# A change to a kernel

A Trainium2 kernel in raw Bass. Each change is traced through the code before it is run; then its result is given, and at the end why.

## The inputs

From the reference program:

~~~python
D_MODEL = 2048
BATCH = 1
SEQ = 256
DEPTH = 2
HEAD_DIM = 128
N_Q_HEADS = 8
N_KV_HEADS = 2
GQA_GROUP = N_Q_HEADS // N_KV_HEADS
N_MEM_HEADS = 4
MEM_TOKENS = 256
SGU_GROUPS = 4
SGU_CHUNK = 128
Q_BLOCK = 128
GRID_W = 64
ROPE_THETA = 10000.0
N_BRANCH = 3
EPS = 1e-6
D_FF = -(-8 * D_MODEL // (3 * 256)) * 256
SGU_WIDTH = SGU_GROUPS * HEAD_DIM
Q_WIDTH = N_Q_HEADS * HEAD_DIM
KV_WIDTH = N_KV_HEADS * HEAD_DIM
MEM_WIDTH = N_MEM_HEADS * HEAD_DIM
GATE_WIDTH = N_BRANCH * D_MODEL
IN_WIDTH = 2 * SGU_WIDTH + Q_WIDTH + 2 * KV_WIDTH + MEM_WIDTH + GATE_WIDTH
SPLIT_IDX = [2 * SGU_WIDTH,
             2 * SGU_WIDTH + Q_WIDTH,
             2 * SGU_WIDTH + Q_WIDTH + KV_WIDTH,
             2 * SGU_WIDTH + Q_WIDTH + 2 * KV_WIDTH,
             2 * SGU_WIDTH + Q_WIDTH + 2 * KV_WIDTH + MEM_WIDTH]
kernel_name = "hybrid_gated_sgu_gqa_memxattn_encoder"
_drawn_inputs = setup_inputs
def setup_inputs(seed: int = 0) -> dict:
    key = jax.random.key(seed)
    ks = jax.random.split(key, 24)
    f32 = jnp.float32
    def nrm(k, shape, fan_in):
        return jax.random.normal(k, shape, f32) * (fan_in ** -0.5)
    def gain(k, shape):
        return 1.0 + 0.05 * jax.random.normal(k, shape, f32)
    L = DEPTH
    return {
        "x": jax.random.normal(ks[0], (BATCH, SEQ, D_MODEL), f32),
        "mem": jax.random.normal(ks[1], (BATCH, MEM_TOKENS, D_MODEL), f32),
        "norm_mix": gain(ks[2], (L, D_MODEL)),
        "w_in": nrm(ks[3], (L, D_MODEL, IN_WIDTH), D_MODEL),
        "gate_b": 0.01 * jax.random.normal(ks[4], (L, N_BRANCH, D_MODEL), f32),
        "sgu_norm": gain(ks[5], (L, HEAD_DIM)),
        "sgu_w": nrm(ks[6], (L, SGU_GROUPS, SGU_CHUNK, SGU_CHUNK), SGU_CHUNK),
        "sgu_b": 1.0 + 0.05 * jax.random.normal(ks[7], (L, SGU_GROUPS, SGU_CHUNK), f32),
        "q_norm": gain(ks[8], (L, HEAD_DIM)),
        "k_norm": gain(ks[9], (L, HEAD_DIM)),
        "mem_norm": gain(ks[10], (L, D_MODEL)),
        "w_mem_kv": nrm(ks[11], (L, D_MODEL, 2 * MEM_WIDTH), D_MODEL),
        "mq_norm": gain(ks[12], (L, HEAD_DIM)),
        "mk_norm": gain(ks[13], (L, HEAD_DIM)),
        "w_br_sgu": nrm(ks[14], (L, SGU_WIDTH, D_MODEL), SGU_WIDTH),
        "w_br_attn": nrm(ks[15], (L, Q_WIDTH, D_MODEL), Q_WIDTH),
        "w_br_mem": nrm(ks[16], (L, MEM_WIDTH, D_MODEL), MEM_WIDTH),
        "w_out": nrm(ks[17], (L, D_MODEL, D_MODEL), D_MODEL),
        "norm_ffn": gain(ks[18], (L, D_MODEL)),
        "w_gate_up": nrm(ks[19], (L, D_MODEL, 2 * D_FF), D_MODEL),
        "w_down": nrm(ks[20], (L, D_FF, D_MODEL), D_FF),
    }
def setup_inputs(seed=0):
    import zlib
    import numpy as np
    out = dict(_drawn_inputs(seed))
    spreads = {}
    factors = {'gate_b': 8.0,
     'q_norm': 8.0,
     'k_norm': 8.0,
     'mem_norm': 8.0,
     'mq_norm': 8.0,
     'mk_norm': 8.0}
    for name, (base, spread) in spreads.items():
        noise = np.random.default_rng([zlib.crc32(name.encode()), seed]).standard_normal(out[name].shape)
        drawn = base * np.exp(spread * noise) if base else spread * noise
        out[name] = __import__('jax').numpy.asarray(drawn.astype(out[name].dtype))
    for name, factor in factors.items():
        out[name] = (out[name] * factor).astype(out[name].dtype)
    return out
~~~

## The kernel

This version passes the check below. Parts that the changes do not touch are left out, as marked.

~~~python
from contextlib import ExitStack
import numpy as np
import concourse.bass as bass
from concourse import mybir
F32 = mybir.dt.float32
F32R = mybir.dt.float32r
I32 = mybir.dt.int32
ALU = mybir.AluOpType
ACT = mybir.ActivationFunctionType
AX_X = mybir.AxisListType.X
P = 128
DEPTH = 2
D = 2048
SEQ = 256
TB = SEQ // P
HD = 128
N_Q, N_KV, N_MEM = 8, 2, 4
# ... lines 18 to 26 left out
COLS = 512
KT = D // P
UNIT_KT = 4
HALF_KT = 2
UNIT = UNIT_KT * COLS
HALF = HALF_KT * COLS
NC = D // COLS
FULL = KT // HALF_KT
RAW_SLOTS = 4
# ... lines 36 to 40 left out
SQ = 32
QUADS = P // SQ
MEMROW_UNIT, XT_UNIT, X_UNIT = RAW_SLOTS + 2, RAW_SLOTS + 3, 3 * RAW_SLOTS
TR_Y0 = 6 + NC
PARTS = ((0, PART), (PART, PART), (2 * PART, LAST))
# ... lines 46 to 82 left out
FFN_ACC = {name: (2, 0, 1)[i % 3] for i, name in enumerate(FFN_ORDER)}
LAST_ACC = FFN_ACC[len(PARTS) - 1, NC - 1]
V_MEM, V_MIX, V_FFN, V_MQ, V_MK, V_SGUB = 0, KT, 2 * KT, 3 * KT, 3 * KT + 1, 3 * KT + 2
# ... lines 86 to 89 left out
    def add(self, name, k=1):
        self.n[name] = self.n.get(name, 0) + k
    def at(self, name, more=0, times=1):
        return self.n.get(name, 0) * times + more
def trunk(nc, weights, x_in, xT_in, mem_in, memT_in, vecs_in, gains_in, sguT_in, rope_in, bias_in, out):
    with ExitStack() as ctx:
        def sb(name, shape, dt=F32):
            return ctx.enter_context(nc.sbuf_tensor(name, shape, dt))
# ... lines 98 to 103 left out
        w_lo = sb("w_lo", [P, SPLIT_SLOTS, HALF], F32R)
        a_hi = sb("a_hi", [P, KT, SEQ], F32R)
        a_lo = sb("a_lo", [P, KT, SEQ], F32R)
        b_hi = sb("b_hi", [P, KT, SEQ], F32R)
        b_lo = sb("b_lo", [P, KT, SEQ], F32R)
        x = sb("x", [P, TB, D])
        y = sb("y", [P, TB * D])
        rows = sb("rows", [P, 6, TB, COLS])
        mem_v = sb("mem_v", [P, TB, COLS])
        mem_kT = sb("mem_kT", [P, N_MEM, SEQ])
        mem_qT = sb("mem_qT", [P, N_MEM, SEQ])
        kT = sb("kT", [P, N_KV, SEQ])
# ... lines 116 to 122 stand in the diff
        stats = sb("stats", [P, 112])
        R_U, R_V, R_KV, R_MQ, R_Q = 0, 1, 2, 3, 4
        R_MK, R_TMP = R_Q, R_Q + 1
        y_rows = y[:, :].rearrange("p (t n) -> p t n", t=TB)
        xT = x[:, :, :].rearrange("p t d -> p (t d)").rearrange("p (k s) -> p k s", k=KT)
        memT = y[:, :].rearrange("p (k s) -> p k s", k=KT)
        mem_rows = rows[:, 0:4, :, :].rearrange("p a t n -> p (a t n)").rearrange("p (t n) -> p t n", t=TB)
        v_rows = rows[:, R_KV, :, N_KV * HD:COLS]
        sguT = qT[:, 0:2, :].rearrange("p a b -> p (a b)")
        gains = qT[:, 2:4, :].rearrange("p a b -> p (a b)")[:, 0:3 * HD]
        rs_mem, rs_x, rs_ffn = stats[:, 0:2], stats[:, 2:4], stats[:, 4:6]
        ss_mem, ss_x, ss_sum = stats[:, 6:8], stats[:, 8:10], stats[:, 10:12]
        ss_ffn = stats[:, 12:20].rearrange("p (t c) -> p t c", t=TB)
        ss, rs, newton, guess = stats[:, 20:28], stats[:, 28:36], stats[:, 36:44], stats[:, 44:52]
# ... lines 137 to 143 left out
        tr = psum("tr", [P, 4, SEQ])
# ... lines 145 to 148 left out
        hi_ready, lo_ready, half_used = sem("hi_ready"), sem("lo_ready"), sem("half_used")
        taken = [sem(f"taken{i}") for i in range(3)]
        tr_done, tr_free = sem("tr_done"), sem("tr_free")
        op_hi = sem("op_hi")
        mem_ready, head_ready = sem("mem_ready"), sem("head_ready")
        rows_ready = sem("rows_ready")
        sig_ready = sem("sig_ready")
        sgu_done, sums_done, rs_ready = sem("sgu_done"), sem("sums_done"), sem("rs_ready")
        mem_loaded = [sem(f"mem_loaded{s}") for s in range(FULL)]
# ... lines 158 to 177 left out
        def columns(c):
            return slice(c * COLS, (c + 1) * COLS) if isinstance(c, int) else bass.ds(c * COLS, COLS)
        def kts(j):
            return slice(4 * j, 4 * j + 4) if isinstance(j, int) else bass.ds(j * 4, 4)
        block = ctx.enter_context(nc.Block())
        @block.sync
        def _(sp):
            stream = weights.rearrange("l u p n -> (l u) p n")
            def load_memory(s):
                kt = slice(s * HALF_KT, (s + 1) * HALF_KT)
                sp.dma_start(memT[:, kt, :], memT_in[:, kt, :]).then_inc(mem_loaded[s], 16)
            def load_unit(u):
                s = u % RAW_SLOTS
# ... lines 191 to 204 stand in the diff
                if u == XT_UNIT:
                    sp.dma_start(xT, xT_in).then_inc(xT_loaded, 16)
                if u == X_UNIT:
                    sp.wait_ge(h_ready, NC)
                    sp.dma_start(x[:, :, :], x_in.rearrange("b (t p) d -> p (b t) d", p=P)).then_inc(x_loaded, 16)
                if u == MEM_UNIT:
                    sp.wait_ge(tr_done, TR_Y0)
                    for s in range(FULL):
                        load_memory(s)
                load_unit(u)
            out_rows = out.rearrange("b (t p) d -> p (b t) d", p=P)
            for c in range(NC - 1):
                sp.wait_ge(x_final, c + 1)
                sp.dma_start(out_rows[:, :, columns(c)], x[:, :, columns(c)]).then_inc(stored, 16)
            for t in range(TB):
                sp.wait_ge(x_final, NC + t)
                sp.dma_start(out_rows[:, t, columns(NC - 1)], x[:, t, columns(NC - 1)]).then_inc(stored, 16)
            sp.wait_ge(stored, 16 * (NC - 1 + TB))
        @block.gpsimd
        def _(pool):
# ... lines 225 to 236 left out
            def scale_head(a):
                pool.wait_ge(inv_ready, n.at("head", 1))
                pool.tensor_tensor(prob(a), prob(a), inv[:, a % 2, :].unsqueeze(2).to_broadcast([P, TB, SEQ]),
                                   ALU.mult).then_inc(prob_ready, 1)
                n.add("head")
            pool.wait_ge(half_used, FULL)
            pool.sem_inc(load_step, 1)
            pool.dma_start(rope[:, :, :, :], rope_in).then_inc(rope_loaded, 16)
            for layer in range(DEPTH):
                pool.wait_ge(scored, n.at("head", 1))
                pool.sem_inc(load_step, 1)
                pool.dma_start(sguT, sguT_in[layer]).then_inc(layer_loaded, 16)
                pool.dma_start(gains, gains_in[layer].to_broadcast([P, 3 * HD])).then_inc(layer_loaded, 16)
# ... lines 250 to 258 left out
        def _(pe):
# ... lines 260 to 284 left out
            def chunk(acc_i, hi, lo, halves=FULL, kt=0, first=0, upto=None, need=()):
                if first == 0:
                    pe.wait_ge(taken[acc_i], n.at(f"acc{acc_i}", 1))
                    n.add(f"acc{acc_i}")
                for h in range(first, halves if upto is None else upto):
                    if h in need:
                        pe.wait_ge(tr_free, n.at("tr", 1 - need[h]))
                    half(acc_i, hi, lo, kt + h * HALF_KT, h == 0, h == halves - 1)
            def transposes(src, blocks=4):
                pe.wait_ge(tr_free, n.at("tr", 1))
                for b in range(blocks):
                    for t in range(TB):
                        tp = pe.transpose(tr[:, b, t * P:(t + 1) * P], src(b, t), ident[:, :])
                tp.then_inc(tr_done, 1)
                n.add("tr")
            def rows_at(r):
                return lambda b, t: rows[:, r, t, b * HD:(b + 1) * HD]
            def x_at(c):
                return lambda b, t: x[:, t, c * COLS + b * P:c * COLS + (b + 1) * P]
            def y_at(c):
                return lambda b, t: y_rows[:, t, c * COLS + b * P:c * COLS + (b + 1) * P]
            def wait_rows():
                n.add("rows")
                pe.wait_ge(rows_ready, n.at("rows"))
            def wait_taken(acc_i):
                pe.wait_ge(taken[acc_i], n.at(f"acc{acc_i}", 1))
# ... lines 311 to 322 left out
            def head_turn(a):
                pe.wait_ge(prob_ready, n.at("turned", 1))
                if a == 0:
                    pe.wait_ge(tr_free, n.at("tr", 1))
# ... lines 327 to 334 left out
            def head_values(a):
# ... lines 336 to 338 left out
                for k in range(TB):
                    if a < N_MEM:
                        v_ = mem_v[:, k, a * HD:(a + 1) * HD]
                    else:
                        kv = (a - N_MEM) // GROUP
                        v_ = v_rows[:, k, kv * HD:(kv + 1) * HD]
# ... lines 345 to 351 left out
            for layer in range(DEPTH):
                A, B = roles[layer]
                for h in range(FULL):
                    n.add("mem")
# ... lines 356 to 382 stand in the diff
                    mm = pe.matmul(acc[2][:, g // 2, g % 2 * SEQ:(g % 2 + 1) * SEQ],
                                   sguT[:, g * P:(g + 1) * P], rows[:, R_V, :, g * HD:(g + 1) * HD],
                                   start=True, stop=True)
                mm.then_inc(sgu_done, 1)
                chunk(0, *A, first=6)
                chunk(1, *A, upto=1)
                wait_rows()
                transposes(rows_at(R_U))
                chunk(1, *A, first=1)
                chunk(0, *A, upto=2)
# ... lines 393 to 414 left out
                chunk(0, *A, upto=FULL - 1)
                pe.wait_ge(head_ready, n.at("valued"))
                pe.wait_ge(exp_done, n.at("head"))
                chunk(0, *A, first=FULL - 1)
                for _ in range(NC - 1):
                    chunk(1, *A)
                    chunk(0, *B, halves=2)
                    chunk(1, *B, halves=2, kt=4)
                    chunk(2, *B, halves=4, kt=8)
                    chunk(0, *A)
# ... lines 425 to 433 stand in the diff
                chunk(2, *B, halves=4, kt=8, first=2)
                chunk(0, *B, upto=3, need={0: 2, 2: 1})
                wait_rows()
# ... lines 437 to 446 stand in the diff
                transposes(x_at(NC - 1))
                chunk(first, *A, first=2, need={2: 2, 4: 1, 6: 0})
                for p, (j0, groups) in enumerate(PARTS):
                    for j in range(j0, j0 + groups):
                        chunk(FFN_ACC["b", j], *A)
                        n.add("tr")
                        if j + 1 < ACT_GROUPS:
                            chunk(FFN_ACC["a", j + 1], *A)
                    acc_of = [FFN_ACC[p, c] for c in range(NC)]
                    if groups == PART:
                        chunk(acc_of[0], *B, need={0: 1, 6: 0})
                        for c in range(1, NC):
                            chunk(acc_of[c], *B)
                    else:
                        halves = 2 * groups
                        chunk(acc_of[0], *B, halves=halves, upto=halves - 2, need={0: 1})
                        chunk(acc_of[1], *B, halves=halves, upto=halves - 2)
                        chunk(acc_of[0], *B, halves=halves, first=halves - 2, need={halves - 2: 0})
                        chunk(acc_of[1], *B, halves=halves, first=halves - 2)
                        for c in range(2, NC):
                            chunk(acc_of[c], *B, halves=halves)
        @block.scalar
# ... lines 469 to 474 stand in the diff
                    slot, part = h // 2 % RAW_SLOTS, h % 2
                    if part == 0:
                        act.wait_ge(raw_loaded[slot], 16 * (h // (2 * RAW_SLOTS) + 1))
                    elif h < 2 * RAW_SLOTS:
                        act.wait_ge(second_loaded[slot], 16)
                    if h >= SPLIT_SLOTS:
                        act.wait_ge(half_used, h - SPLIT_SLOTS + 1)
                    act.activation(w_hi[:, h % SPLIT_SLOTS, :], raw[:, slot, part * HALF:(part + 1) * HALF],
                                   ACT.Copy).then_inc(hi_ready, 1)
                    n.add("half")
            def chunk_done(lead):
                act.wait_ge(half_used, n.at("half", -lead))
            def wait_tr():
                n.add("tr")
                act.wait_ge(tr_done, n.at("tr"))
            def op_gain(hi, kt0, gain):
                wait_tr()
                for k in range(kt0, kt0 + 4):
                    last = act.activation(hi[:, k, :], tr[:, k - kt0, :], ACT.Copy,
                                          scale=vecs_all[:, layer, gain + k:gain + k + 1])
                last.then_inc(op_hi, 1)
# ... lines 496 to 500 left out
            def op_mem(of, s):
                act.wait_ge(mem_loaded[s], 16 * (of + 1))
# ... lines 503 to 506 left out
            def op_plain(hi):
                wait_tr()
                act.activation(hi, tr[:, :, :], ACT.Copy).then_inc(op_hi, 1)
            def turn_out(dst, scale=1.0, blocks=4):
                wait_tr()
                act.activation(dst, tr[:, 0:blocks, :], ACT.Copy, scale=scale).then_inc(tr_free, 1)
            def take_out(acc_i, r, func):
# ... lines 514 to 516 left out
                last.then_inc(taken[acc_i], 1)
                n.add(f"acc{acc_i}")
            def wait_taken(acc_i):
                n.add(f"acc{acc_i}")
                act.wait_ge(taken[acc_i], n.at(f"acc{acc_i}", 1))
# ... lines 522 to 544 left out
            for layer in range(DEPTH):
                (h_hi, h_lo), (m_hi, m_lo) = roles[layer]
                if layer == 0:
# ... lines 548 to 552 left out
                    act.wait_ge(mem_loaded[0], 16)
                    for kt in range(HALF_KT):
                        act.activation(b_hi[:, kt, :], memT[:, kt, :], ACT.Copy,
                                       scale=vecs_all[:, 0, V_MEM + kt:V_MEM + kt + 1]).then_inc(op_hi, 1)
# ... lines 557 to 566 left out
                    row_sums(mem_rows, 1, ss_mem).then_inc(sums_done, 1)
# ... lines 568 to 576 left out
                    act.wait_ge(x_loaded, 16)
                    act.wait_ge(sums_done, 1)
                    row_sums(x, 0, ss_x)
                    split(1)
# ... lines 581 to 616 stand in the diff
                split(5)
                op_plain(m_hi[:, 0:SGU_G, :])
                split(3)
                n.add("acc1")
                split(6)
                turn_out(kT[:, :, :], blocks=N_KV)
                split(2)
                turn_out(mem_qT[:, :, :], vecs_all[:, layer, V_MQ:V_MQ + 1])
# ... lines 625 to 643 left out
                def gates(c):
# ... lines 645 to 651 left out
                    act.activation(rows[:, R_V, :, :], rows[:, R_V, :, :], ACT.Sigmoid).then_inc(sig_ready, 1)
# ... lines 653 to 668 left out
                def x_ready(c):
                    split(5)
                    wait_taken(c % 2)
                    for t in range(TB):
# ... lines 673 to 681 stand in the diff
                    split(4)
                    chunk_done(4)
                    for t in range(TB):
                        last = act.activation(rows[:, R_U, t, :], acc[FFN_ACC["a", j]][:, t, :], ACT.Sigmoid,
                                              scale=rs_ffn[:, t:t + 1])
                    last.then_inc(sig_ready, 1)
                    split(4)
                act.wait_ge(rs_ready, n.at("layer", 2, 2))
# ... lines 690 to 710 left out
        def _(dve):
# ... lines 712 to 715 left out
            def split(halves):
                for _ in range(halves):
                    h = n.n.get("half", 0)
                    slot, part = h // 2 % RAW_SLOTS, h % 2
                    dve.wait_ge(hi_ready, n.at("half", 1))
                    dve.tensor_tensor(w_lo[:, h % SPLIT_SLOTS, :], raw[:, slot, part * HALF:(part + 1) * HALF],
                                      w_hi[:, h % SPLIT_SLOTS, :].bitcast(F32), ALU.subtract).then_inc(lo_ready, 1)
                    n.add("half")
            def chunk_done(lead=4):
                dve.wait_ge(half_used, n.at("half", -lead))
# ... lines 726 to 728 left out
            def op_gain(hi, lo, kt0, gain):
                wait_hi()
                for k in range(kt0, kt0 + 4):
                    last = dve.scalar_tensor_tensor(out=lo[:, k, :], in0=tr[:, k - kt0, :],
                                                    scalar=vecs_all[:, layer, gain + k:gain + k + 1],
                                                    in1=hi[:, k, :].bitcast(F32), op0=ALU.mult, op1=ALU.subtract)
                last.then_inc(tr_free, 1)
            def op_first(kt0):
                wait_hi()
                for k in range(kt0, kt0 + 4):
                    last = dve.scalar_tensor_tensor(out=a_lo[:, k, :], in0=xT[:, k, :],
                                                    scalar=vecs_all[:, 0, V_MIX + k:V_MIX + k + 1],
                                                    in1=a_hi[:, k, :].bitcast(F32), op0=ALU.mult, op1=ALU.subtract)
                last.then_inc(h_ready, 1)
            def op_mem(of, s):
                wait_hi()
                hi, lo = roles[of][1]
                for kt in range(s * HALF_KT, (s + 1) * HALF_KT):
                    last = dve.scalar_tensor_tensor(out=lo[:, kt, :], in0=memT[:, kt, :],
# ... lines 748 to 759 stand in the diff
                                  ).then_inc(tr_free, 1)
            def rsqrt(out_, sums, width, times=None):
                m = out_.shape[-1]
                v, g, b = newton[:, 0:m], out_, guess[:, 0:m]
                dve.tensor_scalar(v, sums, 1.0 / width, EPS, ALU.mult, ALU.add)
                dve.drain()
                dve.tensor_scalar(b.bitcast(I32), v.bitcast(I32), 1, None, ALU.logical_shift_right)
                dve.drain()
                dve.tensor_scalar(g.bitcast(I32), b.bitcast(I32), -1.0, SEED, ALU.mult, ALU.add)
                for _ in range(3):
                    dve.drain()
                    dve.scalar_tensor_tensor(out=b, in0=g, scalar=-0.5, in1=g, op0=ALU.mult, op1=ALU.mult)
                    dve.drain()
                    dve.tensor_tensor(b, b, v, ALU.mult)
                    dve.drain()
                    last = dve.scalar_tensor_tensor(out=g, in0=b, scalar=1.5, in1=g, op0=ALU.add, op1=ALU.mult)
                if times is not None:
                    dve.drain()
                    last = dve.tensor_scalar(g, g, times, None, ALU.mult)
                return last
            def by_head(r, heads=4):
                return rows[:, r, :, 0:heads * HD].rearrange("p t (h d) -> p t h d", h=heads)
            def head_sums(r, tmp, heads=4):
                dve.tensor_tensor(by_head(tmp, heads), by_head(r, heads), by_head(r, heads), ALU.mult)
                dve.drain()
                dve.tensor_reduce(ss[:, 0:TB * heads].rearrange("p (t h) -> p t h", h=heads), by_head(tmp, heads),
                                  AX_X, ALU.add)
                dve.drain()
            def head_norm(r, heads=4):
                by = rs[:, 0:TB * heads].rearrange("p (t h) -> p t h", h=heads).unsqueeze(3)
                return dve.tensor_tensor(by_head(r, heads), by_head(r, heads),
                                         by.to_broadcast([P, TB, heads, HD]), ALU.mult)
            def rotate(r, tmp, tmp2, which, heads, blocks=range(TB)):
                for t in blocks:
                    src = rows[:, r, t, 0:heads * HD]
                    dst = rows[:, tmp2, t, 0:heads * HD].rearrange("p (h a f i) -> p h a f i", h=heads, a=2, f=2)
# ... lines 796 to 803 stand in the diff
                                          ALU.mult)
                dve.drain()
                for t in blocks:
                    last = dve.tensor_tensor(rows[:, r, t, 0:heads * HD], rows[:, tmp, t, 0:heads * HD],
                                             rows[:, tmp2, t, 0:heads * HD], ALU.add)
                return last
            def take_scaled(acc_i, dst, factor):
                chunk_done()
                for t in range(TB):
                    last = dve.tensor_scalar(dst[:, t, :], acc[acc_i][:, t, :], factor[:, t:t + 1], None, ALU.mult)
                last.then_inc(taken[acc_i], 1)
                n.add(f"acc{acc_i}")
            def take_gate(acc_i, dst, k, lead=4):
# ... lines 817 to 822 left out
                last.then_inc(taken[acc_i], 1)
                dve.drain().then_inc(bias_used, 1)
                n.add(f"acc{acc_i}")
                n.add(f"bias{k % 2}")
            def take_x(acc_i, c):
                xc = x[:, :, columns(c)]
                last = dve.tensor_tensor(xc, acc[acc_i][:, :, :], xc, ALU.add)
                n.add(f"acc{acc_i}")
                return last
            def wait_taken(acc_i):
                n.add(f"acc{acc_i}")
                dve.wait_ge(taken[acc_i], n.at(f"acc{acc_i}", 1))
            def head_max(a):
# ... lines 836 to 838 left out
                dve.drain()
# ... lines 840 to 849 left out
                dve.tensor_tensor(m_lo[:, head_kt(a), :], oT_ps[:, a % 2, :], m_hi[:, head_kt(a), :].bitcast(F32),
                                  ALU.subtract).then_inc(head_ready, 1)
            def turn_tables():
                dve.wait_ge(rope_loaded, 16)
# ... lines 854 to 864 stand in the diff
            for layer in range(DEPTH):
                (h_hi, h_lo), (m_hi, m_lo) = roles[layer]
                if layer == 0:
                    dve.wait_ge(first_hi, 1)
# ... lines 869 to 871 left out
                    for kt, done in ((0, first_op), (1, mem_ready)):
                        wait_hi()
                        dve.scalar_tensor_tensor(out=b_lo[:, kt, :], in0=memT[:, kt, :],
                                                 scalar=vecs_all[:, 0, V_MEM + kt:V_MEM + kt + 1],
# ... lines 876 to 886 left out
                    dve.wait_ge(sums_done, n.at("sums"))
# ... lines 888 to 897 left out
                    take_scaled(1, mem_v[:, :, :], rs_mem)
                    split(1)
                    take_scaled(0, rows[:, R_MK, :, :], rs_mem)
                    dve.drain()
# ... lines 902 to 955 stand in the diff
                rsqrt(rs[:, 0:8], ss[:, 0:8], HD)
                dve.drain()
                split(1)
                for t in range(TB):
                    for g in range(SGU_G):
                        v_ = rows[:, R_V, t, g * HD:(g + 1) * HD]
                        last = dve.scalar_tensor_tensor(out=v_, in0=v_, scalar=rs[:, 4 * t + g:4 * t + g + 1],
                                                        in1=gains[:, 0:HD], op0=ALU.mult, op1=ALU.mult)
                last.then_inc(rows_ready, 1)
                split(1)
                split(2)
                dve.wait_ge(sgu_done, n.at("layer", 1))
                for g in range(SGU_G):
                    u_ = rows[:, R_U, :, g * HD:(g + 1) * HD]
                    sp_ = acc[2][:, g // 2, g % 2 * SEQ:(g % 2 + 1) * SEQ].rearrange("p (t d) -> p t d", t=TB)
# ... lines 971 to 976 stand in the diff
                split(1)
                op_plain(slice(0, SGU_G))
                head_sums(R_KV, R_V, N_KV)
                split(1)
                rsqrt(rs[:, 0:TB * N_KV], ss[:, 0:TB * N_KV], HD)
                dve.drain()
                head_norm(R_KV, N_KV)
                dve.drain()
                split(1)
                rotate(R_KV, R_V, R_Q, 2, N_KV).then_inc(rows_ready, 1)
# ... lines 987 to 989 left out
                dve.drain()
# ... lines 991 to 1001 left out
                rotate(R_Q, R_V, R_TMP, 0, 4).then_inc(rows_ready, 1)
                split(1)
                for s in range((NC + 1) * FULL):
# ... lines 1005 to 1010 left out
                    if s == 6:
                        rotate(R_Q + 1, R_V, R_Q, 0, 4).then_inc(rows_ready, 1)
                    if s >= FULL + 3 and s % FULL == 3:
                        c = s // FULL - 1
                        take_gate(c % 2, y_rows[:, :, columns(c)], c)
# ... lines 1016 to 1021 left out
                def wait_sig():
                    n.add("sig")
                    dve.wait_ge(sig_ready, n.at("sig"))
                def gates(c):
# ... lines 1026 to 1032 stand in the diff
                    dve.tensor_tensor(yc, yc, acc[0][:, :, :], ALU.mult).then_inc(taken[0], 1)
                    n.add("acc0")
                def branch(acc_i, r, c):
                    yc = y_rows[:, :, columns(c)]
                    dve.tensor_tensor(rows[:, r, :, :], rows[:, r, :, :], acc[acc_i][:, :, :], ALU.mult
                                      ).then_inc(taken[acc_i], 1)
                    n.add(f"acc{acc_i}")
                    dve.drain()
                    return dve.tensor_tensor(yc, yc, rows[:, r, :, :], ALU.add)
                for c in range(NC - 1):
# ... lines 1043 to 1046 left out
                    split(4)
                    chunk_done()
                    branch(2, R_U, c).then_inc(rows_ready, 1)
                    split(4)
# ... lines 1051 to 1056 stand in the diff
                op_plain(slice(4, 8))
                split(2)
                op_plain(slice(8, 12))
                split(2)
                chunk_done()
                branch(2, R_U, c).then_inc(rows_ready, 1)
# ... lines 1063 to 1084 stand in the diff
                                                        scalar=rs_ffn[:, t:t + 1], in1=rows[:, R_U, t, :],
                                                        op0=ALU.mult, op1=ALU.mult)
                    last.then_inc(taken[acc_i], 1)
                    n.add(f"acc{acc_i}")
# ... lines 1089 to 1093 left out
                def add_x(p, c, before, after):
# ... lines 1095 to 1097 left out
                    take_x(i, c).then_inc(taken[i], 1)
                    if layer == DEPTH - 1 and p == len(PARTS) - 1:
                        dve.drain().then_inc(x_final, 1)
                    split(after)
                for p, (j0, groups) in enumerate(PARTS):
                    for j in range(j0, j0 + groups):
                        if j > j0 or p == 0:
                            gate_inner(j)
                        else:
                            add_x(p - 1, NC - 1, 4, 4)
                        split(4)
# ... lines 1109 to 1119 stand in the diff
                        for c in range(NC - 1):
                            add_x(p, c, 4, 4)
                    else:
                        for k in range(2 * groups * NC - FULL):
                            split(1)
                            if layer + 1 < DEPTH and k % 2 == 1:
# ... lines 1126 to 1131 stand in the diff
            dve.tensor_tensor(xc[:, 0, :], acc[LAST_ACC][:, 0, :], xc[:, 0, :], ALU.add).then_inc(x_final, 1)
            chunk_done(0)
            dve.tensor_tensor(xc[:, 1, :], acc[LAST_ACC][:, 1, :], xc[:, 1, :], ALU.add).then_inc(x_final, 1)
def rope_tables():
    half = HD // 2
# ... lines 1137 to 1141 left out
    sin = np.concatenate([-np.sin(ar), np.sin(ar), -np.sin(ac), np.sin(ac)], axis=1)
# ... lines 1143 to 1153 left out
        at = 0
# ... lines 1155 to 1184 left out
~~~

## The check

Each version is built for the chip and then run in the instruction-level simulator with its race detector on. The run must end, and the outputs must be finite and agree with the reference within bounds. A version can fail by a data race, a semaphore race, a deadlock, NaN or inf, wrong values, a read of memory that it has not written, or a refusal by the build. The simulator fills memory that was never written with NaN and refuses most reads of bytes that still belong to an earlier tile.

## Change 1, to the kernel above

~~~diff
--- before.py
+++ after.py
@@ -116,7 +116,7 @@
         qT = sb("qT", [P, N_Q, SEQ])
         prob_b = sb("prob_b", [P, TB, SEQ])
         rope = sb("rope", [P, 2, TB, HD])
-        turn = sb("turn", [P, 4, TB, HD])
+        turns = sb("turn", [P, 4, TB, HD])
         vecs_all = sb("vecs_all", [P, DEPTH, N_VEC])
         ident = sb("ident", [P, P])
         bias = sb("bias", [P, 2, COLS])
@@ -191,14 +191,14 @@
                 sp.wait_ge(lo_ready, 2 * (u - RAW_SLOTS) + 2)
                 sp.dma_start(raw[:, s, :], stream[u]).then_inc(raw_loaded[s], 16)
             sp.dma_start(raw[:, 0, 0:COLS], stream[0, :, 0:COLS]).then_inc(raw_loaded[0], 16)
-            load_memory(0)
             sp.dma_start(raw[:, 0, COLS:HALF], stream[0, :, COLS:HALF]).then_inc(quarter_loaded, 16)
             for s in range(RAW_SLOTS):
                 if s > 0:
                     sp.dma_start(raw[:, s, 0:HALF], stream[s, :, 0:HALF]).then_inc(raw_loaded[s], 16)
                     load_memory(2 * s)
                 sp.dma_start(raw[:, s, HALF:], stream[s, :, HALF:]).then_inc(second_loaded[s], 16)
-                load_memory(2 * s + 1)
+                if s > 0:
+                    load_memory(2 * s + 1)
             for u in range(RAW_SLOTS, DEPTH * N_UNITS):
                 if u == MEMROW_UNIT:
                     sp.dma_start(mem_rows, mem_in.rearrange("b (t p) d -> p (b t) d", p=P)).then_inc(memrow_loaded, 16)
@@ -356,27 +356,21 @@
                     if n.at("mem") > 1:
                         pe.wait_ge(mem_ready, n.at("mem"))
                     chunk(0, *B, first=h, upto=h + 1)
-                    if layer > 0 and h == 6:
-                        wait_taken(LAST_ACC)
-                        transposes(x_at(0))
+                if layer > 0:
+                    n.add("tr", 2)
                 for h in range(FULL):
                     chunk(1, *B, first=h, upto=h + 1)
-                    if layer > 0 and h in (0, 2, 4):
-                        transposes(x_at(1 + h // 2))
+                    if layer > 0 and h in (1, 4):
+                        wait_taken(LAST_ACC)
+                        transposes(x_at(2 + h // 4))
                 if layer == 0:
                     for h in range(0, FULL, 2):
                         pe.wait_ge(h_ready, h // 2 + 1)
                         chunk(2, *A, first=h, upto=h + 2)
-                    chunk(1, *A, upto=FULL - 1)
-                    wait_rows()
-                    transposes(rows_at(R_MK))
-                    chunk(1, *A, first=FULL - 1)
                 else:
-                    chunk(2, *A, upto=1, need={0: 3})
-                    wait_rows()
-                    transposes(rows_at(R_MK))
-                    chunk(2, *A, first=1, need={2: 3, 4: 2, 6: 1})
-                    chunk(1, *A)
+                    chunk(2, *A, need={0: 3, 2: 2, 4: 1, 6: 0})
+                chunk(1, *A)
+                n.add("tr")
                 chunk(0, *A, upto=6)
                 wait_rows()
                 for g in range(SGU_G):
@@ -425,9 +419,9 @@
                     n.add("rows")
                 chunk(1, *A)
                 chunk(0, *B, halves=2)
+                n.add("tr")
+                chunk(1, *B, halves=2, kt=4)
                 pe.wait_ge(rows_ready, n.at("rows"))
-                transposes(y_at(0))
-                chunk(1, *B, halves=2, kt=4)
                 transposes(y_at(1))
                 chunk(2, *B, halves=4, kt=8, upto=2)
                 transposes(y_at(2))
@@ -437,10 +431,8 @@
                 transposes(y_at(NC - 1))
                 chunk(0, *B, first=3, need={4: 1, 6: 0})
                 for c in range(1, NC):
-                    chunk(c % 2, *B, upto=2)
-                    wait_taken((c - 1) % 2)
-                    transposes(x_at(c - 1))
-                    chunk(c % 2, *B, first=2)
+                    chunk(c % 2, *B)
+                    n.add("tr")
                 first = FFN_ACC["a", 0]
                 chunk(first, *A, upto=2, need={0: 2})
                 wait_taken((NC - 1) % 2)
@@ -469,6 +461,9 @@
         def _(act):
             n = Counts()
             act.dma_start(vecs_all[:, :, :], vecs_in).then_inc(vecs_loaded, 16)
+            for s in range(2):
+                kt = slice(s * HALF_KT, (s + 1) * HALF_KT)
+                act.dma_start(memT[:, kt, :], memT_in[:, kt, :]).then_inc(mem_loaded[s], 16)
             def split(halves):
                 for _ in range(halves):
                     h = n.n.get("half", 0)
@@ -581,36 +576,31 @@
                     row_sums(x, 1, ss_x).then_inc(sums_done, 1)
                     split(2)
                 else:
-                    split(FULL)
-                    split(3)
+                    split(5)
                     wait_taken(LAST_ACC)
                     op_gain(h_hi, 0, V_MIX)
+                    split(3)
+                    split(1)
+                    op_gain(h_hi, 4, V_MIX)
                     split(1)
                     row_sums(x, 0, ss_x)
                     split(1)
-                    op_gain(h_hi, 4, V_MIX)
-                    split(1)
                     row_sums(x, 1, ss_x).then_inc(sums_done, 1)
-                    split(1)
+                    split(2)
                     op_gain(h_hi, 8, V_MIX)
-                    split(1)
+                    split(3)
                     n.add("acc0")
                     split(1)
                     op_gain(h_hi, 12, V_MIX)
-                    split(4)
-                    turn_out(mem_kT[:, :, :], vecs_all[:, layer, V_MK:V_MK + 1])
-                    split(3)
+                    split(7)
                     n.add("acc1")
                     split(4)
                 act.wait_ge(rs_ready, n.at("layer", 1, 2))
                 take_out(2, R_U, ACT.Gelu)
                 split(3 if layer == 0 else 4)
-                if layer == 0:
-                    split(2)
-                    turn_out(mem_kT[:, :, :], vecs_all[:, layer, V_MK:V_MK + 1])
-                    split(2)
-                else:
-                    split(4)
+                split(2)
+                turn_out(mem_kT[:, :, :], vecs_all[:, layer, V_MK:V_MK + 1])
+                split(2)
                 take_out(1, R_V, ACT.Gelu)
                 split(4)
                 n.add("acc0")
@@ -673,9 +663,9 @@
                         last = act.activation(rows[:, R_Q, t, :], x[:, t, columns(c)], ACT.Square,
                                               accum_out=ss_ffn[:, t, c:c + 1])
                     last.then_inc(sums_done, 1)
-                    split(1)
+                    split(1 if c == NC - 1 else 3)
                     op_gain(h_hi, 4 * c, V_FFN)
-                    split(2)
+                    split(2 if c == NC - 1 else 0)
                 for c in range(NC):
                     x_ready(c)
                 def sigmoid_inner(j):
@@ -748,12 +738,20 @@
                                                     scalar=vecs_all[:, of, V_MEM + kt:V_MEM + kt + 1],
                                                     in1=hi[:, kt, :].bitcast(F32), op0=ALU.mult, op1=ALU.subtract)
                 last.then_inc(mem_ready, 1)
-            def turn_inner(part):
+            def rows_of(r):
+                return rows[:, r, :, :]
+            def x_of(c):
+                return x[:, :, columns(c)]
+            def turn(of, part):
+                if part == 0:
+                    dve.wait_ge(tr_free, n.at("tr", 1))
+                    n.add("tr")
                 for pq in range(QUADS):
-                    src = rows[pq * SQ:(pq + 1) * SQ, R_MQ, :, :].rearrange("p t (k f i) -> p t k f i", f=QUADS, i=SQ)
+                    src = of[pq * SQ:(pq + 1) * SQ, :, :].rearrange("p t (k f i) -> p t k f i", f=QUADS, i=SQ)
                     dst = tr[part * SQ:(part + 1) * SQ, :, :].rearrange("p k (t q i) -> p t k q i", t=TB, q=QUADS)
                     last = dve.transpose(dst[:, :, :, pq, :], src[:, :, :, part, :])
-                return last
+                if part == QUADS - 1:
+                    last.then_inc(tr_done, 1)
             def op_plain(kt):
                 wait_hi()
                 dve.tensor_tensor(m_lo[:, kt, :], tr[:, :, :], m_hi[:, kt, :].bitcast(F32), ALU.subtract
@@ -796,8 +794,8 @@
                     parts = src.rearrange("p (h a f i) -> p h a f i", h=heads, a=2, f=2)
                     dve.tensor_tensor(rows[:, tmp, t, 0:heads * HD].rearrange("p (h d) -> p h d", h=heads),
                                       src.rearrange("p (h d) -> p h d", h=heads),
-                                      turn[:, which, t, :].unsqueeze(1).to_broadcast([P, heads, HD]), ALU.mult)
-                    sin = turn[:, which + 1, t, :].rearrange("p (a f i) -> p a f i", a=2, f=2)
+                                      turns[:, which, t, :].unsqueeze(1).to_broadcast([P, heads, HD]), ALU.mult)
+                    sin = turns[:, which + 1, t, :].rearrange("p (a f i) -> p a f i", a=2, f=2)
                     for f in range(2):
                         dve.tensor_tensor(dst[:, :, :, f, :], parts[:, :, :, 1 - f, :],
                                           sin[:, :, f, :].unsqueeze(1).to_broadcast([P, heads, 2, HD // 4]),
@@ -854,11 +852,11 @@
                 dve.wait_ge(layer_loaded, n.at("layer", 32, 32))
                 for i, g in ((0, 1), (2, 2)):
                     gain = gains[:, g * HD:(g + 1) * HD]
-                    dve.tensor_tensor(turn[:, i, :, :], rope[:, 0, :, :],
+                    dve.tensor_tensor(turns[:, i, :, :], rope[:, 0, :, :],
                                       gain.unsqueeze(1).to_broadcast([P, TB, HD]), ALU.mult)
                     swap = gain.rearrange("p (a f i) -> p a f i", a=2, f=2)
                     sin = rope[:, 1, :, :].rearrange("p t (a f i) -> p t a f i", a=2, f=2)
-                    to = turn[:, i + 1, :, :].rearrange("p t (a f i) -> p t a f i", a=2, f=2)
+                    to = turns[:, i + 1, :, :].rearrange("p t (a f i) -> p t a f i", a=2, f=2)
                     for t in range(TB):
                         for f in range(2):
                             dve.tensor_tensor(to[:, t, :, f, :], sin[:, t, :, f, :], swap[:, :, 1 - f, :], ALU.mult)
@@ -902,54 +900,63 @@
                     split(1)
                     head_sums(R_MK, R_TMP)
                     split(2)
-                    split(1)
-                    rsqrt(rs[:, 0:8], ss[:, 0:8], HD)
-                    dve.drain()
-                    split(1)
-                    head_norm(R_MK).then_inc(rows_ready, 1)
-                    split(2)
-                    n.add("sums")
-                    dve.wait_ge(sums_done, n.at("sums"))
-                    rsqrt(rs_x, ss_x, D).then_inc(rs_ready, 1)
-                    split(4)
-                    wait_taken(2)
-                    split(1)
-                    turn_tables()
-                    split(4)
                 else:
                     split(4)
                     chunk_done()
                     take_x(LAST_ACC, NC - 1).then_inc(taken[LAST_ACC], 1)
-                    split(4)
-                    split(3)
+                    split(1)
                     op_gain(h_hi, h_lo, 0, V_MIX)
-                    split(1)
+                    turn(x_of(1), 0)
+                    split(1)
+                    turn(x_of(1), 1)
+                    split(1)
+                    turn(x_of(1), 2)
+                    turn(x_of(1), 3)
+                    split(1)
+                    split(2)
+                    op_gain(h_hi, h_lo, 4, V_MIX)
+                    split(2)
                     take_scaled(0, rows[:, R_MK, :, :], rs_mem)
-                    dve.drain()
-                    split(1)
-                    op_gain(h_hi, h_lo, 4, V_MIX)
-                    split(1)
-                    head_sums(R_MK, R_TMP)
-                    split(1)
+                    n.add("tr")
+                    split(2)
                     op_gain(h_hi, h_lo, 8, V_MIX)
-                    split(1)
-                    rsqrt(rs[:, 0:8], ss[:, 0:8], HD)
-                    dve.drain()
-                    head_norm(R_MK).then_inc(rows_ready, 1)
-                    split(1)
+                    split(2)
+                    n.add("tr")
+                    split(2)
                     op_gain(h_hi, h_lo, 12, V_MIX)
                     split(1)
                     n.add("sums")
                     dve.wait_ge(sums_done, n.at("sums"))
                     rsqrt(rs_x, ss_x, D).then_inc(rs_ready, 1)
-                    split(2)
+                    split(1)
                     take_scaled(1, mem_v[:, :, :], rs_mem)
                     split(1)
-                    turn_tables()
+                    head_sums(R_MK, R_TMP)
                     split(3)
-                    split(FULL)
-                    wait_taken(2)
-                    split(5)
+                split(1)
+                rsqrt(rs[:, 0:8], ss[:, 0:8], HD)
+                dve.drain()
+                split(1)
+                head_norm(R_MK)
+                split(1)
+                if layer == 0:
+                    n.add("sums")
+                    dve.wait_ge(sums_done, n.at("sums"))
+                    rsqrt(rs_x, ss_x, D).then_inc(rs_ready, 1)
+                else:
+                    dve.drain()
+                turn(rows_of(R_MK), 0)
+                split(1)
+                turn(rows_of(R_MK), 1)
+                split(1)
+                turn(rows_of(R_MK), 2)
+                split(1)
+                turn(rows_of(R_MK), 3)
+                split(2)
+                wait_taken(2)
+                split(1)
+                turn_tables()
+                split(4)
                 wait_taken(1)
                 head_sums(R_V, R_TMP)
                 split(1)
@@ -971,6 +978,7 @@
                     last = dve.scalar_tensor_tensor(out=u_, in0=sp_, scalar=vecs_all[:, layer, V_SGUB + g:V_SGUB + g + 1],
                                                     in1=u_, op0=ALU.add, op1=ALU.mult)
                 last.then_inc(rows_ready, 1)
+                n.add("tr", 5)
                 split(2)
                 take_scaled(0, rows[:, R_KV, :, :], rs_x)
                 dve.drain()
@@ -1026,7 +1034,10 @@
                     yc = y_rows[:, :, columns(c)]
                     split(4)
                     take_gate(0, rows[:, R_U, :, :], 4)
-                    split(7)
+                    for k in range(7):
+                        split(1)
+                        if c == NC - 1 and k < QUADS:
+                            turn(y_rows[:, :, columns(0)], k)
                     take_gate(1, rows[:, R_V, :, :], 5, lead=3)
                     split(3)
                     wait_sig()
@@ -1051,6 +1062,7 @@
                 c = NC - 1
                 gates(c)
                 op_plain(slice(0, 4))
+                n.add("tr", NC - 1)
                 split(2)
                 wait_sig()
                 branch(1, R_V, c)
@@ -1063,22 +1075,30 @@
                 split(3)
                 op_plain(slice(12, 16))
                 split(1)
-                for c in range(NC):
+                for c in range(NC - 1):
                     split(4)
                     chunk_done()
                     take_x(c % 2, c).then_inc(taken[c % 2], 1)
-                    split(2)
+                    dve.drain()
+                    for part in range(QUADS):
+                        turn(x_of(c), part)
+                        split(1)
                     op_gain(h_hi, h_lo, 4 * c, V_FFN)
                     n.add("sums")
-                    if c == NC - 1:
-                        split(1)
-                        dve.wait_ge(sums_done, n.at("sums"))
-                        dve.tensor_reduce(ss_sum, ss_ffn, AX_X, ALU.add)
-                        dve.drain()
-                        rsqrt(rs_ffn, ss_sum, D).then_inc(rs_ready, 1)
-                        split(1)
-                    else:
-                        split(2)
+                c = NC - 1
+                split(4)
+                chunk_done()
+                take_x(c % 2, c).then_inc(taken[c % 2], 1)
+                split(2)
+                op_gain(h_hi, h_lo, 4 * c, V_FFN)
+                n.add("tr")
+                n.add("sums")
+                split(1)
+                dve.wait_ge(sums_done, n.at("sums"))
+                dve.tensor_reduce(ss_sum, ss_ffn, AX_X, ALU.add)
+                dve.drain()
+                rsqrt(rs_ffn, ss_sum, D).then_inc(rs_ready, 1)
+                split(1)
                 def take_inner(acc_i, r):
                     for t in range(TB):
                         last = dve.scalar_tensor_tensor(out=rows[:, r, t, :], in0=acc[acc_i][:, t, :],
@@ -1109,11 +1129,9 @@
                         chunk_done()
                         take_inner(FFN_ACC["b", j], R_MQ)
                         dve.drain()
-                        for part in range(QUADS - 1):
-                            turn_inner(part)
+                        for part in range(QUADS):
+                            turn(rows_of(R_MQ), part)
                             split(1)
-                        turn_inner(QUADS - 1).then_inc(tr_done, 1)
-                        split(1)
                         op_plain(kts(j - j0))
                     if groups == PART:
                         gate_inner(j0 + groups)
@@ -1126,6 +1144,8 @@
                                 op_mem(layer + 1, k // 2)
                             if k in (5, 7, 13):
                                 add_x(p, (5, 7, 13).index(k), 0, 0)
+                            if layer + 1 < DEPTH and 7 < k < 8 + QUADS:
+                                turn(x_of(0), k - 8)
                 n.add("layer")
             xc = x[:, :, columns(NC - 1)]
             dve.wait_ge(tail_ready, 1)
~~~

### Trace

1. The hunks in order.
- SBUF tensor `turn` becomes the Python name `turns`, same shape.
- SP drops `load_memory(0)` and `load_memory(1)`; memory slices 2..7 stay on SP.
- PE layer start: x(0), x(1) and R_MK transposes go away (`n.add("tr", 2)`, `n.add("tr")`); x(2), x(3) follow halves 1 and 4 of chunk 1.
- PE tail of the gates: y(0) becomes `n.add("tr")`. PE out-projection: x(0..2) become `n.add("tr")`.
- ACT issues the first two memT DMAs and gets new split positions around `op_gain` and `turn_out`.
- DVE: `turn_inner` becomes `turn(of, part)`, waiting on `tr_free` and incrementing `tr_done`.
- DVE uses it for x(1), R_MK, y(0), x(0..2), R_MQ and the next layer's x(0); `n.add("tr")` covers the PE transposes.

2. Does every memT slice load once with the right count? ACT issues s = 0, 1, each `.then_inc(mem_loaded[s], 16)`. SP's loop with `if s > 0` issues 2..7. The layer 1 reload gives 32, and `op_mem` waits `16 * (of + 1)` = 32. No slice is doubled. Closed.

3. Is the name `turn` safe? The tensor uses in `rotate` and `turn_tables` are all rewritten to `turns`, and `turn` is now the helper. Closed for the printed lines.

4. Does the new transpose have legal operands? It keeps the old 32x32 form, with dst `tr[part * SQ:...]` at partitions 0, 32, 64, 96. For x the t step is 2048 and cannot merge with k, giving three free dims (t, k, i). The dst already had three (t 128, k 256, i 1). The fp32 output to PSUM meets the PSUM page's 4-byte write rule, and the input is SBUF.

5. Do the `tr` counts agree? Layer 0 on DVE: R_MK turn 1; `n.add("tr", 5)` gives 6; y(0) gives 7; `NC - 1` gives 10; x(0..2) 13; x(3) add 14; eleven FFN turns 25; next x(0) 26. PE shows one add for R_MK, y(0) by add, y(1..3) by `transposes`, three adds, x(3), and one add per j. The five between (R_U, KV, MQ and two Q) are partly left out; SP's `TR_Y0 = 6 + NC` = 10 equals 1 + 5 + 4. In layer 1 PE adds 2 for x(0), x(1), while DVE counts x(0) late in layer 0 and x(1) in layer 1. Then two each for x(2), x(3) and one for R_MK. Consistent.

6. Do two engines incrementing `tr_done` race? Every DVE `turn` part 0 waits `tr_free >= tr + 1`, and PE's `transposes` waits the same. For y(0), 7 is needed, meaning six uses freed. PE's y(1) needs 8, meaning y(0) consumed. Each increment follows the free of the previous one.

7. Can layer 1 deadlock? DVE totals: 4, take x(3); 5, gain x(0); turns of x(1) to 7; 10, gain x(1); 14, gain x(2); 18, gain x(3). ACT: 5 gain x(0), 9 gain x(1), 13 gain x(2), 17 gain x(3). PE transposes x(2) after 10 halves and needs x(1) freed at DVE total 10. It transposes x(3) after 13 and needs the free at DVE total 14. ACT's 17 splits come before its read of x(3), and DVE's split 18 comes after ACT's gain. No cycle. DVE's sum stays 37: 24 + 8 + 5. ACT's stays 28.

8. Could `wait_taken(LAST_ACC)` after `chunk(1, ...)` has bumped acc1 wait for itself? D_FF = 5632 gives 11 groups. There are 11 + 11 + 12 = 34 names; the PE loop ends with the last part's column 3, index 33, and 33 % 3 = 0 selects acc 2. The bumped counters are acc0 and acc1. Closed.

9. Are the `need` values right? Layer 1 `{0: 3, 2: 2, 4: 1, 6: 0}` with x(0..3) counted asks for x(0) at h = 0 and all four at h = 6. In the FFN, `{0: 2}` with x(0..2) counted asks for x(0). Both match.

10. y(0) now reaches `tr` earlier. Can ACT's `op_plain` overwrite m_hi kt 0..3 while PE still runs `chunk(0, *B, halves=2)`? Formerly PE order behind that chunk supplied the guard. Let e be the end of `chunk(1, *A)`. DVE reads `acc[0]` only after the splits reach e + 6, so its m_lo write comes late. ACT's position is left out. ACT's split waits `half_used >= h - SPLIT_SLOTS + 1`. SBUF leaves room for about four split slots beside some 187 KiB of printed tensors, and with four slots e + 6 splits imply half e + 2 used. That closes it if ACT stands level with DVE there; it cannot be proved from the print.

11. Does DVE read settled data? The residual columns have `dve.drain()` after `take_x`. R_MK has rsqrt's drains in layer 0 and an explicit one in layer 1. y(0) has the drains in `take_gate`. In layer 1, R_MK's squares are preceded by the drains of `rsqrt(rs_x, ...)`.

12. The next layer's x(0): `add_x(p, 0, 0, 0)` at k = 5 and `turn(x_of(0), 0)` at k = 8, in a loop of 24 - 8 = 16 trips. No drain is printed between them in layer 0. Semaphores into DVE there concern older halves: the take is at total 14, and k = 7 asks for about 12. So no semaphore chain from the take to part 0 is visible. Between them stand the splits of k = 6, 7 and 8, two `op_mem` instructions and another `take_x`. The Trainium skill's VectorE page says the stale same-engine read is removed by a semaphore or by one intervening DVE op. Six intervene, so the values are right; only a detector demanding an explicit fence would object.

13. x(1), taken at k = 7, is turned in layer 1 after `op_gain`. That op waits for ACT, which waited for the `tr_done` of the x(0) turn, a later DVE instruction. Ordered.

14. Does h_hi of layer 1 overwrite an FFN operand still in use? ACT's `wait_taken(LAST_ACC)` precedes `op_gain(h_hi, 0, V_MIX)`, and the take follows the last FFN half. Closed.

15. `rows_ready` loses one increment (`head_norm`) and one PE wait per layer. Other waiters are not printed. The out-projection totals stay 8 per column on ACT (5 + 3, or 5 + 1 + 2) and on DVE.

16. Weighing: counts, progress and operands close. The riskiest access is the undrained DVE read of x(0) at k = 8, closed by six intervening DVE instructions; a strict detector would call it a data race. Second is ACT's m_hi write in step 10. Neither is a certain fault, so the forecast is a pass with real doubt.

Verdict before the run: it passes the check (chance of passing: 60 in 100).

### Result

The version failed with a data race.

~~~text
RaceCondition: Single-core race (core 0)
READ(x) without proper synchronization with prior op WRITE(x) which is DVE instruction #1134, but this READ is only synchronized with DVE instructions through #1130.
Prior Instruction I-19598 : DVE TensorTensor wait:S[half_used]>=474 out=[dt.float32@x_set:[[4096, 128], [2048, 2], [1, 512]]] in=[dt.float32@acc2_set:[[1024, 128], [1, 1024]], dt.float32@x_set:[[4096, 128], [2048, 2], [1, 512]]] op=AluOpType.add  update:S[taken2]++1
Current Instruction I-19611 : DVE StreamTranspose wait:S[tr_free]>=26 out=[dt.float32@tr_set:[[1024, 32], [128, 2], [256, 4], [1, 32]]] in=[dt.float32@x_set:[[4096, 32], [2048, 2], [128, 4], [1, 32]]] 
~~~

## Trying a fix

Step 12 found this access. DVE write #1134, `take_x` of x(0) with `half_used` >= 474, precedes I-19611, `turn(x_of(0), 0)` with `tr_free` >= 26, synchronized only through #1130. Intervening instructions supply no detector ordering; a drain before part 0 must.

~~~diff
--- before.py
+++ after.py
@@ -1145,4 +1145,6 @@
                             if k in (5, 7, 13):
                                 add_x(p, (5, 7, 13).index(k), 0, 0)
+                            if layer + 1 < DEPTH and k == 8:
+                                dve.drain()
                             if layer + 1 < DEPTH and 7 < k < 8 + QUADS:
                                 turn(x_of(0), k - 8)
~~~

The drain at k = 8 follows the takes of x(0) and x(1) and precedes all four x(0) turns, so those reads become ordered. No semaphore count, split or allocation changes. The other new DVE turns already have a drain after their source's last write. What remains is layer 1, which the first race may have hidden: its reordered transposes and left-out scratch uses could still conflict. A pass is the likelier result. Chance of passing: 79 in 100.

The patched version passed the check.

The run confirms that the drain cures the fault; the patched version was not run on a chip. "a drain before part 0 must" is too strong: a semaphore covering the take would also supply the order. The try's sentence that the other new DVE turns "already have a drain" is wrong for x(1): before the patch no printed drain stood between its take at k = 7 and its turn in layer 1, and the chain through ACT in step 13 ordered it. The added drain also waits for the take at k = 7. A drain straight after the k = 5 take is another place, untested.

## Why change 1 failed

The rule comes from the message and from the patched version, which passed: a same-engine read after write on VectorE needs a drain or a semaphore that covers the write, and queue order does not count. Before the change, PE transposed x(0) after `wait_taken(LAST_ACC)`, so a semaphore covered it.

On a chip this pair is probably harmless. The Trainium skill's VectorE page reports the stale read gone with one intervening DVE op, and six stand here: three splits, two `op_mem` instructions and one `take_x`. That is a measurement of other instruction pairs; this one was not run on a chip.

The trace in hindsight. Step 12 found the pair and wrote that "no semaphore chain from the take to part 0 is visible". It then closed the point with a chip observation: "Six intervene, so the values are right; only a detector demanding an explicit fence would object." The check runs with a race detector, so the question was whether anything ordered the pair, not whether the values survive. Step 16 repeated the error by treating the missing fence as a doubt and not as the finding.

The printed code gave the warning. The changed lines put `dve.drain()` between `take_x` and `turn(x_of(c), part)` in the out-projection, and the unchanged code already had one between `take_inner` and the transposes of R_MQ. The k = 8 call had no such line, and the drain in `add_x` is limited to the last part of the last layer.

The recounts in steps 5 and 7 hold (26 for x(0), 37 DVE splits, 28 ACT splits). Step 13's chain through ACT also holds for x(1).

To carry over. When a change moves a read onto the engine that wrote the data, look for a drain or a semaphore covering that write at every call site, including pipelined ones. Intervening instructions on that engine did not satisfy this race detector, even where the VectorE page's measurement suggests that the values survive.
